# A change to a kernel

A Trainium2 kernel in raw Bass. Each change is traced through the code before it is run; then its result is given, and at the end why.

## The inputs

From the reference program:

~~~python
D_MODEL = 1024
BATCH = 1
SEQ = 512
DEPTH = 2
N_MIXERS = 2
MIX_WIDTH = D_MODEL
X_WIDTH = D_MODEL // 4
N_X_HEADS = 4
X_HEAD_DIM = X_WIDTH // N_X_HEADS
SEQ_MIX_WIDTH = MIX_WIDTH - X_WIDTH
LIN_HEAD_DIM = 128
N_LIN_HEADS = SEQ_MIX_WIDTH // LIN_HEAD_DIM
CONV_WIDTH = 4
CHUNK = 64
SB_HEAD_DIM = 64
N_SB_HEADS = SEQ_MIX_WIDTH // SB_HEAD_DIM
SB_BLOCK = 128
N_MEM = 256
D_FF = 4 * D_MODEL
EPS = 1e-6
N_A_LAYERS = (DEPTH + 1) // 2
N_B_LAYERS = DEPTH // 2
IN_A = 4 * SEQ_MIX_WIDTH + 2 * N_LIN_HEADS + X_WIDTH
IN_B = 3 * SEQ_MIX_WIDTH + X_WIDTH
DEPTH_2 = 1
MEM_LEN = 256
POOL_WIDTH = D_MODEL // 2
POOL_WINDOWS = (2, 4, 8, 16)
POOL_GROUPS = len(POOL_WINDOWS)
POOL_GROUP_WIDTH = POOL_WIDTH // POOL_GROUPS
DIFF_HEADS = 4
DIFF_HEAD_DIM = 64
DIFF_V_DIM = 2 * DIFF_HEAD_DIM
Q_WIDTH = DIFF_HEADS * 2 * DIFF_HEAD_DIM
ATTN_WIDTH = DIFF_HEADS * DIFF_V_DIM
MIX_WIDTH_2 = POOL_WIDTH + ATTN_WIDTH
Q_BLOCK = 128
ROPE_THETA = 10000.0
CROSS_HEADS = 4
NORM_EPS = 1e-6
def setup_inputs(seed=0):
    out = dict(first_inputs(seed))
    for name, value in second_inputs(seed + 1).items():
        if name != "x":
            out[name + "_2"] = value
    return out
def setup_inputs(seed=0):
    import zlib
    import numpy as np
    out = dict(_drawn_inputs(seed))
    spreads = {}
    factors = {'mem_norm': 3.485,
     'dt_bias_a': 8.0,
     'g_mix_2': 8.0,
     'pool_scale_2': 8.0,
     'lambda_q1_2': 8.0,
     'lambda_k1_2': 8.0,
     'lambda_q2_2': 4.113,
     'lambda_k2_2': 8.0,
     'g_subln_2': 34.511,
     'g_cross_2': 8.0,
     'g_mem_2': 8.0,
     'g_mlp_2': 16.411,
     'g_final_2': 8.03}
    for name, (base, spread) in spreads.items():
        noise = np.random.default_rng([zlib.crc32(name.encode()), seed]).standard_normal(out[name].shape)
        drawn = base * np.exp(spread * noise) if base else spread * noise
        out[name] = jnp.asarray(drawn.astype(out[name].dtype))
    for name, factor in factors.items():
        out[name] = (out[name] * factor).astype(out[name].dtype)
    return out
~~~

## The kernel

This version passes the check below. Parts that the changes do not touch are left out, as marked.

~~~python
import numpy as np
import concourse.bass as bass
from concourse import mybir
from contextlib import ExitStack
F32 = mybir.dt.float32
F32R = mybir.dt.float32r
ALU = mybir.AluOpType
ACT = mybir.ActivationFunctionType
AX = mybir.AxisListType
P = 128
S = 512
D = 1024
KD = D // P
NB = S // P
MEM = 256
MB = MEM // P
W = 768
NT = W // P
H_LIN = 6
UC = 256
# ... lines 21 to 31 left out
U0, NU, KIND = {}, {}, []
for _name, _n, _kind in PHASES:
    U0[_name], NU[_name] = len(KIND), _n
# ... lines 35 to 56 left out
NCON = _at
SB_OFF = [0, 512, 1024, 896]
SB_WID = [512, 384, 256, 128]
SB_ALL = 1280
# ... lines 61 to 74 left out
def program(nc, ws, xt_in, memt_in, memt2_in, par_in, con_in, rope_in, rcnt_in, out):
    ctx = ExitStack()
    with ctx:
        def sb(name, shape, dt=F32, scope=ctx, align=32):
            return scope.enter_context(nc.sbuf_tensor(name, shape, dt, align_bytes=align))
        sems = {}
# ... lines 81 to 84 left out
        RSC = sb("RSC", [P, NB])
        EPST = sb("EPST", [P, 1])
        ONE1 = sb("ONE1", [P, 1])
        WARM = sb("WARM", [P, 1])
        MST = sb("MST", [P, 2, 4, NB])
# ... lines 90 to 95 left out
        XT = sb("XT", [P, KD, S])
# ... lines 97 to 99 left out
        Y = sb("Y", [P, KD, S])
# ... lines 101 to 108 left out
        PS = ctx.enter_context(nc.psum_tensor("PS", [P, 8, 512], F32))
        PSF = PS[:, :, :].rearrange("p b n -> p (b n)")
        def con(name, width=P):
            return CON[:, CCOL[name]:CCOL[name] + width]
# ... lines 113 to 126 left out
            CX = sb("CX", [P, 2, S], scope=sc)
            BGT = sb("BGT", [12, S], scope=sc)
            SMALL = sb("SMALL", [P, 8, 24], scope=sc)
            RQK = sb("RQK", [P, 2 * NT, NB], scope=sc)
# ... lines 131 to 141 left out
        with ExitStack() as sc:
            QKB = sb("QKB", [P, 2 * NT, S], scope=sc)
            QB, KB = QKB[:, 0:NT, :], QKB[:, NT:2 * NT, :]
            MO = sb("MO", [P, 2, S], scope=sc)
            VB = sb("VB", [P, NT, NB, P], scope=sc)
            MQB = sb("MQB", [P, 2, S], scope=sc)
            TAIL = sb("TAIL", [P, 2, 640], scope=sc)
            ABUF = sb("ABUF", [P, SB_ALL], scope=sc)
        with ExitStack() as sc:
# ... lines 151 to 156 left out
            LAM = sb("LAM", [P, 8], scope=sc)
            PA = sb("PA", [P, 2, 16 + S], scope=sc)
            DST = sb("DST", [P, 5, 4 * NB], scope=sc)
            DMX = sb("DMX", [P, 2, 2, NB], scope=sc)
# ... lines 161 to 164 left out
        with ExitStack() as sc:
            CQ = sb("CQ", [P, KD, S], scope=sc)
            CQ_END = sb("CQ_END", [P, 4, S], scope=sc)
            CK = sb("CK", [P, KD, MEM], scope=sc)
            CV = sb("CV", [P, MB, D], scope=sc)
        YF = Y[:, :, :].rearrange("p k n -> p (k n)")
        CONV_IN = [YF[:, 0:515], YF[:, 520:1035]]
        CONV_ACC = [YF[:, 1040:1552], YF[:, 1560:2072]]
        HALF = [YF[:, 512 * e:512 * e + 512] for e in range(2)]
        HALFT = [YF[:, 1024 + 512 * e:1536 + 512 * e] for e in range(2)]
        PROB = [YF[:, 1024 * e:1024 * e + 1024] for e in range(2)]
        PROBT = [YF[:, 2048 + 1024 * e:3072 + 1024 * e] for e in range(2)]
        SP = [YF[:, SB_ALL * e:SB_ALL * (e + 1)] for e in range(2)]
        AW = [ABUF[:, :], YF[:, 2 * SB_ALL:3 * SB_ALL]]
        DP0 = [YF[:, SB_ALL * e:SB_ALL * (e + 1)] for e in range(2)]
        DP1 = YF[:, 2 * SB_ALL:3 * SB_ALL]
# ... lines 181 to 212 left out
        def emptied(kind, u, j, i=None, step=0):
            return lin(EMPTIED[kind][u] + j + 1, 2 * step, i)
# ... lines 215 to 228 left out
        def mlp_tiles(L):
# ... lines 230 to 238 stand in the diff
        def diagonals(ap):
            return ap.rearrange("p (i x n) -> p x i n", i=2, x=5)[:, 3:5, :, :]
        def sb_at(h, i):
            return (5 * h + i, 3 + h, 8 + h)[max(i - 2, 0)] * P
        block = ctx.enter_context(nc.Block())
        @block.sync
        def _(sp):
            for k in range(0, KD, 2):
                sp.dma_start(STG[0][:, k:k + 2, :].rearrange("p k n -> p (k n)"),
                             ws[0, :, k * UC:(k + 2) * UC]).then_inc(sems[f"first{k // 2}"], 16)
# ... lines 249 to 306 left out
            pool.wait_ge(sems["emptied_dve"], emptied("dve", U0["B.mlp"] + 31, 1))
# ... lines 308 to 311 left out
            pool.wait_ge(sems["ma_out"], 16)
# ... lines 313 to 318 left out
        def _(pe):
            I_ = con("ident")
            def mm(o, l, r, start, stop, **kw):
                return pe.matmul(o, l, r, start=start, stop=stop, **kw)
# ... lines 323 to 343 left out
            def wait_bank(u, j, i=None, step=0):
                if u >= 2:
                    kind = KIND[u - 2]
                    pe.wait_ge(sems[f"emptied_{kind}"], emptied(kind, u - 2, j, i, step))
# ... lines 348 to 395 left out
            def memory_rows(u, xh, xl, split=None):
                s = u % 2
                if u == 0:
                    for k in range(KD):
# ... lines 400 to 404 left out
                        for t in range(MB):
                            bank = early_bank(0, t)
# ... lines 407 to 415 left out
                for t in range(MB):
                    if not early:
                        wait_bank(u, t)
                    bank = early_bank(u, t) if early else PS[:, 2 * s + t, 0:UC]
                    xs = slice(t * P, (t + 1) * P)
                    for k in range(KD):
                        if split is not None and t == 0:
                            pe.wait_ge(sems["hl"], split_done(split, k))
                        mm(bank, xh[:, k, xs], WH[s][:, k, :], k == 0, False)
                        mm(bank, xl[:, k, xs], WH[s][:, k, :], False, False)
                        last = mm(bank, xh[:, k, xs], WL[s][:, k, :], False, k == KD - 1)
                    last.then_inc(sems["tile"], 1)
            def value_rows(u, beside):
# ... lines 429 to 437 stand in the diff
                        mm(bank, HL[:, k, xs], WH[s][:, k, :], False, False)
                        last = mm(bank, HH[:, k, xs], WL[s][:, k, :], False, k == KD - 1)
                        if t % 2 and k == KD - 1:
# ... lines 441 to 447 stand in the diff
                        pe.wait_ge(sems["ma_exp"], 2 * (8 * a + i))
                    else:
                        ready()
                    for b in range(2):
                        last = mm(PS[:, sbank, b * MEM:(b + 1) * MEM], blk(q(h), 2 * half + b), k(h), True, True)
                    last.then_inc(sems["ma_s"], 1)
                def turn(i):
                    pe.wait_ge(sems["ma_p"], 8 * a + i + 1)
                    if i:
                        pe.wait_ge(sems["ma_out"], 8 * a + i)
# ... lines 458 to 462 left out
                def weigh(i):
                    h = i // 2
                    pe.wait_ge(sems["ma_pt"], 8 * a + i + 1)
# ... lines 466 to 480 left out
                def scores(h):
                    e = h % 2
                    if h >= 2:
                        pe.wait_ge(sems["ma_exp"], 4 * (8 + h - 1))
                    for b in range(NB):
                        for c in range(chunks):
                            last = mm(PSF[:, (4 * e) * 512 + b * MEM:(4 * e) * 512 + (b + 1) * MEM], blk(q(h, c), b), k(h, c),
                                      c == 0, c == chunks - 1)
                    last.then_inc(sems["ma_s"], 1)
                def turn(h):
                    e = h % 2
                    pe.wait_ge(sems["ma_p"], 16 + h + 1)
                    if h >= 2:
                        pe.wait_ge(sems["ma_out"], 16 + h - 1)
# ... lines 495 to 501 left out
                    pe.wait_ge(sems["ma_pt"], 16 + h + 1)
# ... lines 503 to 520 left out
                        pe.wait_ge(sems["emptied_dve"], emptied("dve", U0[name] + r, j))
# ... lines 522 to 549 left out
            def delta_net():
                def per(n, k, e, g):
                    return lin(2 * (k - 1) + e + 1, 2 * n, g)
                with pe.Fori(0, H_LIN // 2) as g:
# ... lines 554 to 627 left out
                    for e in range(2):
                        pe.wait_ge(sems["ors"], per(1, 1, e, g))
                        for b in range(NB):
                            last = mm(PS[:, 4 * e, b * P:(b + 1) * P], ORT[e][:, 1, b:b + 1].to_broadcast([P, P]), I_, True, True)
# ... lines 632 to 672 stand in the diff
                                  skip_group_check=True)
                    last.then_inc(sems["sb_rc"], 1)
                def apply(n):
                    e, g, c = n % 2, n // 2, n % 2
                    pe.wait_ge(sems["sb_cap"], n + 1)
                    if c == 0 and g >= 2:
                        pe.wait_ge(sems["hl"], split_done("B.mix", g))
                    for i, (t, j) in enumerate(SB_BLOCKS[c]):
                        for h in range(2):
# ... lines 682 to 695 stand in the diff
                if t:
                    pe.wait_ge(sems["rope_sin"], t)
                x = (QC if t < 4 else KC)[:, t % 4, :]
                mm(PS[:, 7, :], con("swap"), x, True, True).then_inc(sems["rope_mm"], 1)
# ... lines 700 to 713 left out
            def layer_c_mixer():
                def scores(h, c):
                    pe.wait_ge(sems["df_exp"], 8 * (h - 1) + 4 * c + 4)
                    for b in (3, 2, 0, 1):
                        o = 1536 * c + DF_OFF[b]
                        last = mm(PSF[:, o:o + DF_WID[b]], QC[64 * c:64 * c + 64, h, b * P:(b + 1) * P],
                                  KC[64 * c:64 * c + 64, h, 0:DF_WID[b]], True, True)
                    last.then_inc(sems["df_s"], 1)
# ... lines 722 to 740 left out
                pe.wait_ge(sems["emptied_dve"], emptied("dve", U0["C.gate"] + 3, 1))
# ... lines 742 to 783 left out
                pe.wait_ge(sems["emptied_act"], emptied("act", U0["AB"[L] + ".mem"], 1))
# ... lines 785 to 805 left out
                    last.then_inc(sems["l2ss"], 1)
                if n == 0:
                    pe.wait_ge(sems["emptied_dve"], emptied("dve", U0["A.bg"], 1))
# ... lines 809 to 818 left out
                                     lambda: pe.wait_ge(sems["emptied_dve"], emptied("dve", U0["A.memq"], 1)))
            for r in range(NU["A.gate"]):
                product(U0["A.gate"] + r, None, 0, HH, HL, between=lambda: beside_gate(2 * r),
                        beside=lambda n: memory_a(16 * r + n))
                beside_gate(2 * r + 1)
            pe.wait_ge(sems["emptied_dve"], emptied("dve", U0["A.gate"] + 2, 1))
# ... lines 825 to 829 left out
            projection("B.qk", split="B.in", norm="B.in")
            projection("B.memq")
            memory_b = memory_beside(1, lambda h: MQB[(h % 2) * 64:(h % 2) * 64 + 64, h // 2, :],
# ... lines 833 to 840 stand in the diff
            mlp(1)
            finish_post("B.post2")
            projection("C.u", split="C.in", norm="C.in")
            projection("C.qk")
# ... lines 845 to 855 left out
                    pe.wait_ge(sems["emptied_act"], emptied("act", U0["C.mem"] + 2 * pr + 1, 1))
# ... lines 857 to 866 left out
            pe.wait_ge(sems["emptied_dve"], emptied("dve", U0["C.cq"] + 3, 1))
# ... lines 868 to 873 left out
        def _(act):
            def A(o, i, f, **kw):
                return act.activation(o, i, f, **kw)
            def split_hi(u, i=None, step=0):
                s = u % 2
                act.wait_ge(sems[f"load{s}"], lin(16 * (u // 2 + s), 8 * step, i))
                if u >= 2:
                    act.wait_ge(sems["tile"], lin(2 * u - 2, 2 * step, i))
                A(WH[s][:, :, :], STG[s][:, :, :], ACT.Copy).then_inc(sems["hi"], 1)
# ... lines 883 to 902 left out
            def units(name, norm=None, evac=None, behind=None, post=None):
                def fn(u, i, step):
                    first = u == U0[name] and i is None
                    if norm and first:
                        root(norm)
                        if u + 2 < UNITS:
                            split_hi(u + 2)
                        factor(norm)
                    if evac:
                        for j in range(2):
                            evac(u, i, step, j)
                    if post and u == U0[name] + NU[name] - 1:
                        root(post)
                    if not (norm and first) and u + 2 < UNITS:
                        split_hi(u + 2, i, step)
                    if behind:
                        behind(u - U0[name])
                run_phase(act, name, fn)
# ... lines 921 to 927 left out
                    A(dst(t), PS[:, 2 * (u % 2) + t, 0:UC], ACT.Copy, scale=RSC[:, t:t + 1]).then_inc(sems["emptied_act"], 1)
# ... lines 929 to 936 left out
                    act.wait_ge(sems["emptied_dve"], emptied("dve", u, j, i, step))
# ... lines 938 to 958 left out
                        act.wait_ge(sems["emptied_dve"], emptied("dve", ub + 28 + r, k % 2))
# ... lines 960 to 965 left out
            def out_tile(name, sums):
                def evac(u, i, step, j):
                    k = 2 * (u - U0[name]) + j
                    act.wait_ge(sems["tile"], 2 * u + j + 1)
                    bank = PS[:, 2 * (u % 2) + j, :]
                    square(sums, k, bank)
                    A(Y[:, k, :], bank, ACT.Copy).then_inc(sems["emptied_act"], 1)
                return evac
# ... lines 974 to 980 stand in the diff
                for b in range(2):
                    A(HALF[e][:, b * MEM:(b + 1) * MEM], PS[:, sbank, b * MEM:(b + 1) * MEM], ACT.Exp, scale=64 ** -0.5,
                      bias=MST[:, e, 1, b:b + 1], accum_out=MST[:, e, 2, b:b + 1]).then_inc(sems["ma_exp"], 1)
            def half_turned(a, i):
# ... lines 985 to 1001 stand in the diff
                    act.wait_ge(sems["ma_nm"], 16 + h + 1)
                    if h >= 2:
                        act.wait_ge(sems["ma_tr"], 16 + h - 1)
                    for b in range(NB):
                        A(PROB[e][:, b * MEM:(b + 1) * MEM], PSF[:, 2048 * e + b * MEM:2048 * e + (b + 1) * MEM], ACT.Exp,
                          scale=scale, bias=MST[:, e, 1, b:b + 1], accum_out=MST[:, e, 2, b:b + 1]).then_inc(sems["ma_exp"], 1)
# ... lines 1008 to 1012 left out
                    A(PROBT[e], PSF[:, 2048 * e + 1024:2048 * e + 2048], ACT.Copy).then_inc(sems["ma_pt"], 1)
# ... lines 1014 to 1018 left out
                    last.then_inc(sems["ma_out"], 1)
# ... lines 1020 to 1028 left out
            def mix_hi(q, k, src):
                A(HH[:, k, :], src, ACT.Copy).then_inc(sems["hh"], 1)
            def delta_net():
                def per(n, k, e, g):
                    return lin(2 * (k - 1) + e + 1, 2 * n, g)
                with act.Fori(0, H_LIN // 2) as g:
# ... lines 1035 to 1043 left out
                    for lv in range(1, 7):
                        for e in range(2):
# ... lines 1046 to 1048 left out
                            A(YT[e], PS[:, 4 * e + 1, :], ACT.Copy).then_inc(sems["lv_yc"], 1)
# ... lines 1050 to 1052 left out
                    for e in range(2):
                        act.wait_ge(sems["ow"], per(1, 1, e, g))
                        A(ORT[e][:, 0, :], ORT[e][:, 0, :], ACT.Sqrt, scale=1.0 / P)\
                            .then_inc(sems["ort"], 1)
                    for e in range(2):
                        act.wait_ge(sems["obc"], per(1, 1, e, g))
# ... lines 1059 to 1087 stand in the diff
                A(HH[:, g, :], PS[:, SB_OUT[g % 2], :], ACT.Copy).then_inc(sems["hh"], 1)
            def values(name, dst):
                def fn(r):
                    for j in range(2):
                        t = 2 * r + j
                        act.wait_ge(sems["vtr"], VIDX[name] + t + 1)
                        A(dst[:, t, :, :].rearrange("p b n -> p (b n)"), PS[:, 5 + t % 2, :], ACT.Copy).then_inc(sems["vrow"], 1)
# ... lines 1095 to 1130 left out
                      scale=RSC[:, t:t + 1]).then_inc(sems["emptied_act"], 1)
# ... lines 1132 to 1152 left out
                act.wait_ge(sems["emptied_dve"], emptied("dve", u, j, i, step))
# ... lines 1154 to 1166 left out
            def square_qk(t):
                if t >= 4:
                    act.wait_ge(sems["l2ss"], t - 3)
                elif t == 0:
                    act.wait_ge(sems["ss"], 2)
                act.wait_ge(sems["silu"], t + 1)
                A(SQ[:, t % 4, :], QKV[:, t, :], ACT.Square).then_inc(sems["l2sq"], 1)
            def decays_1():
                act.wait_ge(sems["bg"], 1)
                A(sm[1], par("a_log", 0, 24), ACT.Exp).then_inc(sems["sc_act"], 1)
                A(sm[5], BG[:, 0:6, :].rearrange("p h b -> p (h b)"), ACT.Exp, scale=-1.0).then_inc(sems["sc_act"], 1)
                act.wait_ge(sems["sc_dve"], 2)
                A(sm[2], sm[2], ACT.Exp, scale=-1.0).then_inc(sems["sc_act"], 1)
                act.wait_ge(sems["sc_act"], 3)
                A(sm[2], sm[2], ACT.Ln, bias=ONE1[:, 0:1]).then_inc(sems["sc_act"], 1)
            def decays_2():
                act.wait_ge(sems["gc_mm"], 1)
                gc = PS[:, 5, 64:88].rearrange("p (h b) -> p h b", b=NB)
                gl = PS[:, 5, 96:120].rearrange("p (h b) -> p h b", b=NB)
                A(SC[:, :, 4, :], gc, ACT.Copy).then_inc(sems["sc_act"], 1)
                A(sm[7], PS[:, 5, 64:88], ACT.Exp).then_inc(sems["sc_act"], 1)
# ... lines 1188 to 1216 stand in the diff
                A(GATES[:, t, :], TMP[t // 3][t % 3][:, :], ACT.Silu).then_inc(sems["gate_silu"], 1)
            act.wait_ge(sems["gate_silu"], NT)
            delta_net()
            for k in range(KD):
                if k < NT:
                    act.wait_ge(sems["gated"], k + 1)
                elif k == NT:
                    act.wait_ge(sems["ma_out"], 8)
# ... lines 1225 to 1230 left out
            units("B.qk", norm="B.in")
            units("B.memq")
            def value_tiles(r, j):
                u = U0["B.v"] + r
# ... lines 1235 to 1258 stand in the diff
            operand("B.mlp", "B.mlp", XT, "pre_mlp1", lambda k: x_new("B.post", k), used=U0["B.mlp"])
            mlp(1)
            operand("C.in", "C.in", XT, "g_mix", lambda k: x_new("B.post2", k), used=U0["C.u"])
            units("C.u", norm="C.in")
            units("C.qk")
            value_units("C.v", VC)
            def gate_sig(u, i, step, j):
                k = 2 * (u - U0["C.gate"]) + j
                act.wait_ge(sems["emptied_dve"], emptied("dve", u, j))
# ... lines 1268 to 1319 left out
                            lambda k: act.wait_ge(sems["emptied_dve"], emptied("dve", U0["C.out"] + k // 2, k % 2)),
# ... lines 1321 to 1329 left out
            act.wait_ge(sems["ma_out"], 20)
# ... lines 1331 to 1339 left out
        def _(dve):
# ... lines 1341 to 1344 left out
            def split_lo(u, i=None, step=0):
                s = u % 2
                dve.wait_ge(sems["hi"], lin(u + 1, step, i))
                tt(WL[s][:, :, :], STG[s][:, :, :], WH[s][:, :, :].bitcast(F32), ALU.subtract).then_inc(sems["lo"], 1)
# ... lines 1349 to 1356 left out
            def units(name, norm=None, evac=None, behind=None, post=False):
                def fn(u, i, step):
                    first = u == U0[name] and i is None
                    if norm and first:
                        invert(norm)
                        split_lo(u + 2)
                        dve.wait_ge(sems["rs"], copies_done(norm))
                    if evac:
                        for j in range(2):
                            dve.wait_ge(sems["tile"], lin(2 * u + j + 1, 2 * step, i))
                            evac(u, i, step, j)
                    if not (norm and first) and u + 2 < UNITS and not (post and u == U0[name] + NU[name] - 1):
                        split_lo(u + 2, i, step)
                    if behind:
                        behind(u - U0[name])
                run_phase(dve, name, fn)
# ... lines 1373 to 1376 left out
                    tt(o, PS[:, 2 * (u % 2) + j, :], RS[:, :], ALU.mult).then_inc(sems["emptied_dve"], 1)
# ... lines 1378 to 1381 left out
                    tt(dst[:, k, :], dst[:, k, :], PS[:, 2 * (u % 2) + j, :], ALU.add).then_inc(sems["emptied_dve"], 1)
# ... lines 1383 to 1392 left out
                    stt(RR[:, t % 2, :], bank, 0.0, RS[:, :], ALU.max, ALU.mult).then_inc(sems["emptied_dve"], 1)
                    dve.wait_ge(sems["emptied_dve"], emptied("dve", u, j, i, step))
# ... lines 1395 to 1400 left out
                    tt(dst[:, t, :], dst[:, t, :], PS[:, 2 * (u % 2) + j, :], ALU.add).then_inc(sems["emptied_dve"], 1)
# ... lines 1402 to 1426 left out
            def post_and_operand(post, gain, q, gain_in, u_next):
# ... lines 1428 to 1430 left out
                    dve.wait_ge(sems["emptied_act"], emptied("act", U0[post[0] + ".out"] + 3, 1))
# ... lines 1432 to 1443 left out
                split_lo(u_next)
# ... lines 1445 to 1451 stand in the diff
            def half_normalise(a, i):
                e, n = i % 2, 8 * a + i
                dve.wait_ge(sems["ma_exp"], 2 * n + 2)
                dve.reciprocal(MST[:, e, 3, 0:2], MST[:, e, 2, 0:2]).then_inc(sems["ma_ri"], 1)
                dve.wait_ge(sems["ma_ri"], n + 1)
                p = HALF[e].rearrange("p (b m) -> p b m", b=2)
                tt(p, p, MST[:, e, 3, 0:2].unsqueeze(2).to_broadcast([P, 2, MEM]), ALU.mult).then_inc(sems["ma_p"], 1)
            def memory_half(a, i):
                half_normalise(a, i)
                if i + 1 < 8:
                    half_top(a, i + 1)
# ... lines 1463 to 1474 left out
                    dve.wait_ge(sems["ma_exp"], 4 * n - 28)
                    dve.reciprocal(MST[:, e, 3, :], MST[:, e, 2, :]).then_inc(sems["ma_ri"], 1)
                    dve.wait_ge(sems["ma_ri"], n + 1)
                    p = PROB[e].rearrange("p (b m) -> p b m", b=NB)
                    tt(p, p, MST[:, e, 3, :].unsqueeze(2).to_broadcast([P, NB, MEM]), ALU.mult).then_inc(sems["ma_p"], 1)
# ... lines 1480 to 1485 left out
            def mix_lo(q, n, src, k=None):
                k = n if k is None else k
                dve.wait_ge(sems["hh"], split_done(q, n))
                tt(HL[:, k, :], src, HH[:, k, :].bitcast(F32), ALU.subtract).then_inc(sems["hl"], 1)
# ... lines 1490 to 1574 left out
            def stick_breaking():
                def softplus(n):
                    e, c = n % 2, n % 2
                    dve.wait_ge(sems["sb_l"], n + 1)
# ... lines 1579 to 1588 left out
                        tt(tail[:, :, 0, :], five[:, :, 1, :], tail[:, :, 1, :], ALU.add).then_inc(sems["sb_t"], 1)
# ... lines 1590 to 1605 stand in the diff
                    t = 2 * (u - U0[name]) + j
                    if t >= 2:
                        dve.wait_ge(sems["vtr"], VIDX[name] + t - 1)
                    tt(Y[:, t % 2, :], PS[:, 2 * (u % 2) + j, :], RS[:, :], ALU.mult).then_inc(sems["emptied_dve"], 1)
# ... lines 1610 to 1635 left out
                tt(CONV_IN[j][:, 3:3 + S], PS[:, 2 * (u % 2) + j, :], RS[:, :], ALU.mult).then_inc(sems["emptied_dve"], 1)
# ... lines 1637 to 1652 left out
                    tt(BGT[:, :], PS[0:12, 2 * (u % 2), :], RS[0:12, :], ALU.mult).then_inc(sems["emptied_dve"], 2)
# ... lines 1654 to 1661 left out
            def decays_1():
                dve.wait_ge(sems["bg_tr"], 1)
                dve.tensor_copy(BG[:, :, :], PS[:, 5, 0:48].rearrange("p (b h) -> p h b", b=NB)).then_inc(sems["bg"], 1)
                dve.wait_ge(sems["bg"], 1)
                sc(tt(sm[0], BG[:, 6:12, :].rearrange("p h b -> p (h b)"), par("dt", 0, 24), ALU.add))
                sc(stt(sm[2], sm[0], -1.0, sm[0], ALU.mult, ALU.max))
                dve.wait_ge(sems["sc_act"], 4)
                sc(stt(sm[3], sm[0], 0.0, sm[2], ALU.max, ALU.add))
                sc(stt(SC[:, :, 0, :], hb(sm[3]), -1.0, hb(sm[1]), ALU.mult, ALU.mult))
                sc(dve.tensor_scalar(sm[5], sm[5], 1.0, None, ALU.add))
                sc(dve.reciprocal(SC[:, :, 1, :], hb(sm[5])))
            def decays_2():
                dve.wait_ge(sems["sc_act"], 7)
                sc(tt(hb(sm[0]), hb(PS[:, 5, 96:120]), SC[:, :, 4, :], ALU.subtract))
                sc(tt(SC[:, :, 5, :], SC[:, :, 1, :], hb(sm[7]), ALU.mult))
                dve.wait_ge(sems["l2rt"], 1)
                sc(stt(SC[:, :, 3, :], RQK[:, 0:6, :], P * P * EPS, RQK[:, 0:6, :], ALU.mult, ALU.mult))
                sc(dve.reciprocal(SC[:, :, 2, :], RQK[:, 6:12, :]))
                dve.wait_ge(sems["sc_act"], 8)
            def gate_tile(u, i, step, j):
# ... lines 1682 to 1702 stand in the diff
                    tt(QKV[:, t, :], QKV[:, t, :], GATES[:, t, :], ALU.mult).then_inc(sems["gated"], 1)
            apply_gates()
            for k in range(KD):
                mix_lo("A.mix", k, QKV[:, k, :] if k < NT else CX[:, k - NT, :])
# ... lines 1707 to 1710 left out
            def qk_tile(u, i, step, j):
# ... lines 1712 to 1716 left out
                stt(o, PS[:, 2 * (u % 2) + j, :], 64 ** -0.5 if t < NT else 1.0, RS[:, :], ALU.mult, ALU.mult)\
                    .then_inc(sems["emptied_dve"], 1)
# ... lines 1719 to 1731 stand in the diff
            mlp(1)
            post_and_operand("B.post2", "post_mlp1", "C.in", "g_mix", U0["C.u"] + 1)
            for n in range(2):
                dve.tensor_tensor_reduce(out=PA[:, n, 64:128], in0=par(("lq1", "lq2")[n], 0, 64), in1=par(("lk1", "lk2")[n], 0, 64),
                                         scale=1.0, scalar=0.0, op0=ALU.mult, op1=ALU.add, accum_out=LAM[:, n:n + 1])\
# ... lines 1737 to 1739 left out
            def pool_windows(g):
# ... lines 1741 to 1745 left out
                    dve.wait_ge(sems["emptied_dve"], emptied("dve", U0["C.u"] + 1, 1))
                else:
                    dve.wait_ge(sems["pool_z"], g)
                for lv in range(g + 1):
                    dve.wait_ge(sems["pool_s"], before + lv)
                    dst = PA[:, lv % 2, :]
# ... lines 1752 to 1922 left out
    con = np.zeros((P, NCON), f)
# ... lines 1924 to 1954 left out
~~~

## The check

Each version is built for the chip and then run in the instruction-level simulator with its race detector on. The run must end, and the outputs must be finite and agree with the reference within bounds. A version can fail by a data race, a semaphore race, a deadlock, NaN or inf, wrong values, a read of memory that it has not written, or a refusal by the build. The simulator fills memory that was never written with NaN and refuses most reads of bytes that still belong to an earlier tile.

## Change 1, to the kernel above

~~~diff
--- before.py
+++ after.py
@@ -230,9 +230,12 @@
             return (UPH, UPL, HH, HL) if L == 2 else (HH, HL, UPH, UPL)
         POSTS = ["A.post", "A.post2", "B.post", "B.post2"]
         VIDX = {"C.v": 0}
-        MEM_BANKS = (4, 7)
-        GATE_PLACES = {"scores": 1, "turn": 7, "weigh": 9, "every": 5}
-        VALUE_PLACES = {"scores": 4, "turn": 15, "weigh": 19, "every": 10}
+        MEM_BANKS = ((4, 7), (3, 7))
+        GATE_PLACES = {"scores": 0, "turn": 8, "weigh": 12, "every": 5}
+        VALUE_PLACES = {"scores": 1, "turn": 16, "weigh": 24, "every": 10}
+        STICK_PLACE = 62
+        def value_bank(p):
+            return (p + 2) % 3
         SB_BLOCKS = (((3, 0), (3, 1), (3, 2), (3, 3), (0, 0)), ((2, 0), (2, 1), (1, 0), (2, 2), (1, 1)))
         SB_BASE = (2048, 0)
         SB_OUT = (7, 3)
@@ -429,9 +432,14 @@
                 s, r = u % 2, u - U0["B.v"]
                 pe.wait_ge(sems["lo"], u + 1)
                 for t in range(NB):
-                    if t % 2 == 0:
-                        wait_bank(u, t // 2)
-                    bank = PS[:, 2 * s + t // 2, (t % 2) * UC:(t % 2 + 1) * UC]
+                    p = 2 * r + t // 2
+                    if t % 2 == 0 and p == 0:
+                        pe.wait_ge(sems["emptied_dve"], emptied("dve", U0["B.qk"] + 5, 0))
+                    elif t % 2 == 0 and p < 3:
+                        pe.wait_ge(sems["emptied_dve"], emptied("dve", U0["B.memq"], p - 1))
+                    elif t % 2 == 0:
+                        pe.wait_ge(sems["emptied_act"], emptied("act", U0["B.v"] + (p - 3) // 2, (p - 3) % 2))
+                    bank = PS[:, value_bank(p), (t % 2) * UC:(t % 2 + 1) * UC]
                     xs = slice(t * P, (t + 1) * P)
                     for k in range(KD):
                         mm(bank, HH[:, k, xs], WH[s][:, k, :], k == 0, False)
@@ -441,7 +449,7 @@
                             last.then_inc(sems["tile"], 1)
                         beside(32 * r + 8 * t + k)
             def memory_beside(a, q, k, v, places, ready):
-                sbank, tbank = MEM_BANKS
+                sbank, tbank = MEM_BANKS[a]
                 def scores(i):
                     h, half = i // 2, i % 2
                     if i:
@@ -632,41 +640,39 @@
                         last.then_inc(sems["obc"], 1)
                     for e in range(2):
                         pe.wait_ge(sems["o_done"], per(1, 1, e, g))
+            def stick_block(n, h, i, count=1):
+                o = SB_BASE[n % 2] + sb_at(h, i)
+                return PSF[:, o:o + count * P]
+            def stick_scores(n):
+                g, c = n // 2, n % 2
+                if n >= 2:
+                    pe.wait_ge(sems["sb_a"], n - 1)
+                elif n == 1:
+                    pe.wait_ge(sems["emptied_act"], emptied("act", U0["B.v"] + 2, 1))
+                for x, h, i in ((0, 0, 4), (1, 1, 0), (2, 0, 0), (3, 1, 1), (4, 0, 1), (5, 1, 2), (6, 0, 2), (7, 1, 3),
+                                (8, 0, 3), (9, 1, 4)):
+                    t, j = SB_BLOCKS[c][i]
+                    hs = slice(64 * h, 64 * h + 64)
+                    if x == 9:
+                        pe.wait_ge(sems["sb_half"], n + 1)
+                    last = mm(stick_block(n, h, i), KB[hs, g, j * P:(j + 1) * P], QB[hs, g, t * P:(t + 1) * P], x < 3, False,
+                              skip_group_check=True)
+                    if x == 0:
+                        last.then_inc(sems["sb_half"], 1)
+                last.then_inc(sems["sb_z"], 1)
             def stick_breaking():
-                def block(n, h, i, count=1):
-                    o = SB_BASE[n % 2] + sb_at(h, i)
-                    return PSF[:, o:o + count * P]
-                def scores(n):
-                    g, c = n // 2, n % 2
-                    if n >= 2:
-                        pe.wait_ge(sems["sb_a"], n - 1)
-                    elif n == 0:
-                        pe.wait_ge(sems["ma_exp"], 32)
-                    else:
-                        pe.wait_ge(sems["emptied_act"], emptied("act", U0["B.v"] + 2, 1))
-                    for x, h, i in ((0, 0, 4), (1, 1, 0), (2, 0, 0), (3, 1, 1), (4, 0, 1), (5, 1, 2), (6, 0, 2), (7, 1, 3),
-                                    (8, 0, 3), (9, 1, 4)):
-                        t, j = SB_BLOCKS[c][i]
-                        hs = slice(64 * h, 64 * h + 64)
-                        if x == 9:
-                            pe.wait_ge(sems["sb_half"], n + 1)
-                        last = mm(block(n, h, i), KB[hs, g, j * P:(j + 1) * P], QB[hs, g, t * P:(t + 1) * P], x < 3, False,
-                                  skip_group_check=True)
-                        if x == 0:
-                            last.then_inc(sems["sb_half"], 1)
-                    last.then_inc(sems["sb_z"], 1)
                 def tails(n):
                     e, c = n % 2, n % 2
                     pe.wait_ge(sems["sb_t"], n + 1)
                     for h in range(2):
                         if c == 0:
-                            mm(block(n, h, 0, 2), con("neg_ones"), TAIL[:, e, 256 * h:256 * h + 256], False, False,
+                            mm(stick_block(n, h, 0, 2), con("neg_ones"), TAIL[:, e, 256 * h:256 * h + 256], False, False,
                                skip_group_check=True)
-                            mm(block(n, h, 2), con("neg_ones"), SP[e][:, sb_at(h, 3):sb_at(h, 3) + P], False, False, skip_group_check=True)
+                            mm(stick_block(n, h, 2), con("neg_ones"), SP[e][:, sb_at(h, 3):sb_at(h, 3) + P], False, False, skip_group_check=True)
                         else:
-                            mm(block(n, h, 0), con("neg_ones"), TAIL[:, e, 256 * h:256 * h + P], False, False,
+                            mm(stick_block(n, h, 0), con("neg_ones"), TAIL[:, e, 256 * h:256 * h + P], False, False,
                                skip_group_check=True)
-                            mm(block(n, h, 1, 2), con("neg_ones"), diagonals(SP[e])[:, h, :, :], False, False,
+                            mm(stick_block(n, h, 1, 2), con("neg_ones"), diagonals(SP[e])[:, h, :, :], False, False,
                                skip_group_check=True)
                     for o, w in ((0, 512), (512, 512), (1024, 256)):
                         last = mm(PSF[:, SB_BASE[e] + o:SB_BASE[e] + o + w], con("neg_tri"), SP[e][:, o:o + w], False, True,
@@ -682,14 +688,13 @@
                             last = mm(PS[64 * h:64 * h + 64, SB_OUT[g % 2], t * P:(t + 1) * P], VB[:, g, j, 64 * h:64 * h + 64],
                                       AW[e][:, sb_at(h, i):sb_at(h, i) + P], i == 0 and c == 0, j == t, skip_group_check=True)
                     last.then_inc(sems["sb_o"], 1)
-                scores(0)
-                scores(1)
+                stick_scores(1)
                 for n in range(12):
                     tails(n)
                     if n:
                         apply(n - 1)
                     if n + 2 < 12:
-                        scores(n + 2)
+                        stick_scores(n + 2)
                 apply(11)
             def rope_swap(t):
                 pe.wait_ge(sems["emptied_dve"], emptied("dve", U0["C.qk"] + t // 2, t % 2))
@@ -833,8 +838,12 @@
                                      lambda h: KT_MEM[1][(h % 2) * 64:(h % 2) * 64 + 64, h // 2, :],
                                      lambda h, m: V_MEM[1][:, m, h * 64:h * 64 + 64], VALUE_PLACES,
                                      lambda: pe.wait_ge(sems["emptied_dve"], emptied("dve", U0["B.memq"], 1)))
+            def beside_values(n):
+                memory_b(n)
+                if n == STICK_PLACE:
+                    stick_scores(0)
             for r in range(NU["B.v"]):
-                value_rows(U0["B.v"] + r, memory_b)
+                value_rows(U0["B.v"] + r, beside_values)
             stick_breaking()
             projection("B.out", split="B.mix", order=(6, 7, 0, 1, 2, 3, 4, 5))
             finish_post("B.post")
@@ -974,7 +983,7 @@
             def x_new(name, k):
                 act.wait_ge(sems["x_new"], 8 * POSTS.index(name) + k + 1)
             def half_soft(a, i):
-                sbank, e = MEM_BANKS[0], i % 2
+                sbank, e = MEM_BANKS[a][0], i % 2
                 act.wait_ge(sems["ma_nm"], 8 * a + i + 1)
                 if i >= 2:
                     act.wait_ge(sems["ma_tr"], 8 * a + i - 1)
@@ -985,17 +994,20 @@
                 act.wait_ge(sems["ma_tr"], 8 * a + i + 1)
                 if i >= 2:
                     act.wait_ge(sems["ma_o"], 8 * a + i - 1)
-                A(HALFT[i % 2], PS[:, MEM_BANKS[1], :], ACT.Copy).then_inc(sems["ma_pt"], 1)
+                A(HALFT[i % 2], PS[:, MEM_BANKS[a][1], :], ACT.Copy).then_inc(sems["ma_pt"], 1)
             def half_result(a, i, dst):
                 h = i // 2
                 act.wait_ge(sems["ma_o"], 8 * a + i + 1)
                 A(dst[64 * (h % 2):64 * (h % 2) + 64, h // 2, (i % 2) * MEM:(i % 2 + 1) * MEM],
-                  PS[64 * (h % 2):64 * (h % 2) + 64, MEM_BANKS[1], 0:MEM], ACT.Copy).then_inc(sems["ma_out"], 1)
-            def memory_half(a, i, dst):
-                half_turned(a, i)
-                if i + 1 < 8:
-                    half_soft(a, i + 1)
-                half_result(a, i, dst)
+                  PS[64 * (h % 2):64 * (h % 2) + 64, MEM_BANKS[a][1], 0:MEM], ACT.Copy).then_inc(sems["ma_out"], 1)
+            def memory_halves(a, dst, beside):
+                half_soft(a, 0)
+                for i in range(8):
+                    if i < 7:
+                        half_soft(a, i + 1)
+                    half_turned(a, i)
+                    beside(i)
+                    half_result(a, i, dst)
             def cross_attention(dst, scale):
                 def soft(h):
                     e = h % 2
@@ -1059,29 +1071,39 @@
                         A(BT[e], PS[:, 4 * e, :], ACT.Copy).then_inc(sems["obs"], 1)
                     for e in range(2):
                         act.wait_ge(sems["o_done"], per(1, 1, e, g))
+            def stick_size(n):
+                e = n % 2
+                act.wait_ge(sems["sb_z"], n + 1)
+                if n >= 2:
+                    act.wait_ge(sems["sb_rc"], n - 1)
+                A(SP[e], PSF[:, SB_BASE[e]:SB_BASE[e] + SB_ALL], ACT.Abs).then_inc(sems["sb_az"], 1)
+            def stick_exp(n):
+                act.wait_ge(sems["sb_az"], n + 1)
+                A(SP[n % 2], SP[n % 2], ACT.Exp, scale=-1.0).then_inc(sems["sb_e"], 1)
+            def stick_log(n):
+                act.wait_ge(sems["sb_e"], n + 1)
+                A(SP[n % 2], SP[n % 2], ACT.Ln, bias=ONE1[:, 0:1]).then_inc(sems["sb_l"], 1)
             def stick_breaking():
-                def logs(n):
-                    e = n % 2
-                    act.wait_ge(sems["sb_z"], n + 1)
-                    if n >= 2:
-                        act.wait_ge(sems["sb_rc"], n - 1)
-                    A(SP[e], PSF[:, SB_BASE[e]:SB_BASE[e] + SB_ALL], ACT.Abs).then_inc(sems["sb_az"], 1)
-                    act.wait_ge(sems["sb_az"], n + 1)
-                    A(SP[e], SP[e], ACT.Exp, scale=-1.0).then_inc(sems["sb_e"], 1)
-                    act.wait_ge(sems["sb_e"], n + 1)
-                    A(SP[e], SP[e], ACT.Ln, bias=ONE1[:, 0:1]).then_inc(sems["sb_l"], 1)
-                logs(0)
-                logs(1)
+                stick_size(1)
+                stick_exp(1)
+                stick_log(1)
                 for n in range(12):
                     e = n % 2
                     act.wait_ge(sems["sb_rc"], n + 1)
                     if n >= 2:
                         act.wait_ge(sems["sb_o"], n - 1)
                     A(AW[e], PSF[:, SB_BASE[e]:SB_BASE[e] + SB_ALL], ACT.Exp).then_inc(sems["sb_a"], 1)
+                    if n == 2:
+                        for k in (6, 7):
+                            mix_hi("B.mix", k, MO[:, k - NT, :])
                     if n % 2 == 1 and n >= 3:
                         pair_out(n // 2 - 1)
                     if n + 2 < 12:
-                        logs(n + 2)
+                        stick_size(n + 2)
+                        stick_exp(n + 2)
+                        stick_log(n + 2)
+                    if n == 10:
+                        split_hi(U0["B.out"] + 1)
                 pair_out(NT - 1)
             def pair_out(g):
                 act.wait_ge(sems["sb_o"], 2 * g + 2)
@@ -1188,29 +1210,25 @@
                 A(SC[:, :, 7, :], gl, ACT.Exp).then_inc(sems["sc_act"], 1)
                 act.wait_ge(sems["sc_dve"], 7)
                 A(SC[:, :, 6, :], SMALL[:, 0, :].rearrange("p (h b) -> p h b", b=NB), ACT.Exp).then_inc(sems["sc_act"], 1)
-            def within_gate(r):
-                if r == 0:
-                    half_soft(0, 0)
-                memory_half(0, 3 * r, CX)
-                memory_half(0, 3 * r + 1, CX)
-                if r < 2:
-                    square_qk(4 * r + 4)
-                    square_qk(4 * r + 5)
-                    memory_half(0, 3 * r + 2, CX)
-            def behind_gate(r):
-                if r == 0:
+            def beside_memory(i):
+                if i == 0:
+                    square_qk(4)
+                    square_qk(5)
+                elif i == 1:
                     decays_1()
-                if r < 2:
-                    square_qk(4 * r + 6)
-                    square_qk(4 * r + 7)
-                else:
-                    decays_2()
-                    act.wait_ge(sems["l2ss"], 2 * NT)
-                    A(RQK[:, :, :].rearrange("p t b -> p (t b)"), PS[:, 6, 0:48], ACT.Sqrt, bias=EPST[:, 0:1])\
-                        .then_inc(sems["l2rt"], 1)
+                elif i in (2, 5):
+                    split_hi(U0["A.gate"] + i // 2 + 1)
+                elif i in (3, 4, 6):
+                    square_qk((6, 8, 0, 10)[i - 3])
+                    square_qk((7, 9, 0, 11)[i - 3])
+            act.preload_act_table_set("natural_log_exp_and_others")
             for t in range(4):
                 square_qk(t)
-            units("A.gate", evac=lambda u, i, step, j: within_gate(u - U0["A.gate"]) if j == 0 else None, behind=behind_gate)
+            memory_halves(0, CX, beside_memory)
+            split_hi(U0["A.out"] + 1)
+            decays_2()
+            act.wait_ge(sems["l2ss"], 2 * NT)
+            A(RQK[:, :, :].rearrange("p t b -> p (t b)"), PS[:, 6, 0:48], ACT.Sqrt, bias=EPST[:, 0:1]).then_inc(sems["l2rt"], 1)
             act.wait_ge(sems["tile"], 2 * U0["A.out"])
             for t in range(NT):
                 act.wait_ge(sems["emptied_dve"], emptied("dve", U0["A.gate"] + t // 2, t % 2))
@@ -1235,24 +1253,31 @@
                 act.wait_ge(sems["tile"], 2 * u + j + 1)
                 for t in (2 * j, 2 * j + 1):
                     last = A(VB[:, 2 * r:2 * r + 2, t, :],
-                             PS[:, 2 * (u % 2) + j, (t % 2) * UC:(t % 2 + 1) * UC].rearrange("p (a n) -> p a n", a=2), ACT.Copy,
-                             scale=RSC[:, t:t + 1])
+                             PS[:, value_bank(2 * r + j), (t % 2) * UC:(t % 2 + 1) * UC].rearrange("p (a n) -> p a n", a=2),
+                             ACT.Copy, scale=RSC[:, t:t + 1])
                 last.then_inc(sems["emptied_act"], 1)
+            def beside_memory(i):
+                if i == 1:
+                    value_tiles(0, 0)
+                elif i == 2:
+                    value_tiles(0, 1)
+                elif i == 3:
+                    split_hi(U0["B.v"] + 2)
+                elif i == 4:
+                    value_tiles(1, 0)
+                elif i == 5:
+                    value_tiles(1, 1)
+                    stick_size(0)
+                elif i == 6:
+                    stick_exp(0)
+                elif i == 7:
+                    stick_log(0)
             act.preload_act_table_set("natural_log_exp_and_others")
             act.wait_ge(sems["rsc"], sums_done("B.in"))
-            half_soft(1, 0)
-            for r in range(3):
-                memory_half(1, (0, 2, 5)[r], MO)
-                value_tiles(r, 0)
-                memory_half(1, (1, 3, 6)[r], MO)
-                if r:
-                    memory_half(1, (4, 7)[r - 1], MO)
-                value_tiles(r, 1)
-                split_hi(U0["B.v"] + r + 2)
-            act.wait_ge(sems["tile"], 2 * U0["B.out"])
-            act.wait_ge(sems["ma_out"], 16)
-            for k in (6, 7):
-                mix_hi("B.mix", k, MO[:, k - NT, :])
+            memory_halves(1, MO, beside_memory)
+            value_tiles(2, 0)
+            value_tiles(2, 1)
+            split_hi(U0["B.out"])
             stick_breaking()
             A(WARM[:, :], EPST[:, :], ACT.Sqrt)
             units("B.out", evac=out_tile("B.out", "B.post"), post="B.post")
@@ -1445,7 +1470,7 @@
             def half_top(a, i):
                 e, n = i % 2, 8 * a + i
                 dve.wait_ge(sems["ma_s"], n + 1)
-                dve.tensor_reduce(MST[:, e, 0, 0:2], PS[:, MEM_BANKS[0], :].rearrange("p (b m) -> p b m", b=2), AX.X, ALU.max)\
+                dve.tensor_reduce(MST[:, e, 0, 0:2], PS[:, MEM_BANKS[a][0], :].rearrange("p (b m) -> p b m", b=2), AX.X, ALU.max)\
                     .then_inc(sems["ma_max"], 1)
                 dve.wait_ge(sems["ma_max"], n + 1)
                 dve.tensor_scalar(MST[:, e, 1, 0:2], MST[:, e, 0, 0:2], -(64 ** -0.5), None, ALU.mult).then_inc(sems["ma_nm"], 1)
@@ -1590,16 +1615,21 @@
                     else:
                         tt(tail[:, :, 0, :], five[:, :, 1, :], d[:, :, 0, :], ALU.add).then_inc(sems["sb_t"], 1)
                 softplus(0)
+                split_lo(U0["B.out"])
                 softplus(1)
                 for n in range(12):
                     e, g = n % 2, n // 2
                     dve.wait_ge(sems["sb_a"], n + 1)
                     d = diagonals(AW[e])
                     tt(d, d, both("cap"), ALU.min).then_inc(sems["sb_cap"], 1)
+                    if n == 2:
+                        for q, k in enumerate((6, 7)):
+                            mix_lo("B.mix", q, MO[:, k - NT, :], k)
                     if n % 2 == 1 and n >= 3:
                         mix_lo("B.mix", g + 1, PS[:, SB_OUT[(g - 1) % 2], :], g - 1)
                     if n + 2 < 12:
                         softplus(n + 2)
+                split_lo(U0["B.out"] + 1)
                 mix_lo("B.mix", NT + 1, PS[:, SB_OUT[(NT - 1) % 2], :], NT - 1)
             def vstage(name):
                 def evac(u, i, step, j):
@@ -1682,21 +1712,17 @@
                 t = 2 * (u - U0["A.gate"]) + j
                 dve.wait_ge(sems["tile"], 2 * u + j + 1)
                 tt(TMP[t // 3][t % 3][:, :], PS[:, 2 * (u % 2) + j, :], RS[:, :], ALU.mult).then_inc(sems["emptied_dve"], 1)
-            def memory_gate(r):
-                if r == 0:
-                    half_top(0, 0)
-                for i in range(3 * r, min(3 * r + 3, 8)):
-                    memory_half(0, i)
+            half_top(0, 0)
             for r in range(NU["A.gate"]):
                 u = U0["A.gate"] + r
-                memory_gate(r)
+                for i in ((0, 1, 2, 3), (4, 5, 6), (7,))[r]:
+                    memory_half(0, i)
+                    if i == 1:
+                        decays_1()
                 gate_tile(u, None, 0, 0)
                 gate_tile(u, None, 0, 1)
                 split_lo(u + 2)
-                if r == 0:
-                    decays_1()
-                elif r == 2:
-                    decays_2()
+            decays_2()
             delta_net()
             def apply_gates():
                 for t in range(NT):
@@ -1719,13 +1745,10 @@
             units("B.qk", norm="B.in", evac=qk_tile)
             units("B.memq", evac=scaled_to(lambda t: MQB[:, t, :], "B.memq"))
             half_top(1, 0)
-            for r in range(3):
-                for i in ((0, 1), (2, 3, 4), (5, 6, 7))[r]:
-                    memory_half(1, i)
-                split_lo(U0["B.v"] + r + 2)
-            dve.wait_ge(sems["tile"], 2 * U0["B.out"])
-            for n, k in enumerate((6, 7)):
-                mix_lo("B.mix", n, MO[:, k - NT, :], k)
+            for i in range(8):
+                memory_half(1, i)
+                if i == 3:
+                    split_lo(U0["B.v"] + 2)
             stick_breaking()
             units("B.out", post=True)
             post_and_operand("B.post", "post_mix1", "B.mlp", "pre_mlp1", U0["B.mlp"] + 1)
~~~

### Trace

1. Hunks in order.
 - Constants: `MEM_BANKS` becomes ((4,7),(3,7)), the place tables change, and `STICK_PLACE` = 62 and `value_bank` (banks 0 to 2) are new.
 - PE `value_rows`: new bank and new `emptied_*` waits.
 - PE: `stick_scores` is lifted out, its `ma_exp` 32 wait for n = 0 is gone, and it is called at place 62.
 - ACT: `memory_half` becomes `memory_halves` with a `beside` hook.
 - ACT stick-breaking: `logs` is split into `stick_size`, `stick_exp` and `stick_log`, touching SP and PS banks 4 to 6 for n = 0.
 - ACT layer A: `decays_1`, most of the `square_qk` calls and two of the `split_hi` calls are placed inside `beside_memory`.
 - ACT layer B: value tiles and the stick pieces for n = 0 go inside `beside_memory`.
 - DVE: `half_top` bank, split_lo/mix_lo order, and layer A and B loop order.

2. Layer A places. Scores(i) sit at 5i, turn(i) at 8+5i, weigh(i) at 12+5i. The last is weigh(7) at 47, and three units of 16 places give 0..47. Can PE and DVE block each other? DVE runs halves 0 to 3 before gate tile 0. Half 3 ends with `half_top(0, 4)`, which needs `ma_s` 5 from place 20, in unit 1. Unit 2 is the first that needs gate 0 emptied, and it starts at place 32. DVE passes first. Halves 4 to 6 end with `half_top(0, 7)`, scores at place 35 in unit 2; A.out needs gate 1 emptied later. No cycle.

3. Layer A weights. `split_hi` for i = 2 takes U0+2, for i = 5 takes U0+3, and after the halves A.out+1. DVE splits U0+2, U0+3, U0+4 in that order, so `hi` stays in sequence. For i = 2 the `tile` wait needs unit 0 complete, and ACT is already past turn(2) at place 18. The closing line is `act.wait_ge(sems["tile"], lin(2 * u - 2, 2 * step, i))`.

4. Squares and decays in layer A. (6,8,0,10)[i-3] gives tiles 6,7 at i=3, 8,9 at i=4, 10,11 at i=6, after 4,5 at i=0; the order of `l2sq` holds. `decays_1` on DVE comes after half 1, on ACT at i = 1 after `half_soft(0, 2)`, whose `ma_nm` 3 DVE produced in half 1. DVE's wait on `sc_act` 4 is met by ACT's four increments, which need `sc_dve` 2, given before it. `beside_gate` is left out, so its own waits cannot be read.

5. B value banks. p runs 0..5 with banks 2,0,1,2,0,1. p=0 waits B.qk+5 tile 0, p=1 and 2 wait B.memq tiles 0 and 1, p=3..5 wait ACT's emptying of p-3. ACT reads `value_bank(2 * r + j)`, the same bank. Memory uses 3 and 7, so the eight banks are divided as 0-2 values, 3 and 7 memory, 4-6 for stick n = 0 (`SB_BASE[0]` = 2048, width 1280: floats 2048 to 3327). In PSUM the early start finds free banks: whatever used bank 4 to 6 before (B.qk, B.memq) was emptied by DVE before PE passed p=0 to 2 or `ready`.

6. `stick_scores(1)` writes bank 0 to 2. It waits emptied_act for B.v+2 tile 1, which is ACT's last value tile, so banks 0 to 2 are free. The bank-3 use by SB_OUT comes in a later `apply`, for pair 1. Closed by `U0["B.v"] + 2, 1`.

7. Does `stick_scores(0)` at place 62 block PE? It needs `sb_half` 1, from its own first matmul, and Q and K are already in QKB. It passes. Scores(6) is at 61, turn(5) at 66, weigh(4) at 64, turn(6) at 76, turn(7) at 86, weigh(7) at 94; 96 places exist. So at 62 the memory attention still has halves 4 to 7 open.

8. Now the SBUF side of the early stick work. `stick_size(0)` runs `A(SP[e], PSF[...], ACT.Abs)` with SP[0] = `YF[:, 0:1280]`. Memory halves use `HALF = [YF[:, 512 * e:512 * e + 512] ...]`, columns 0:512 and 512:1024, and HALFT[0] = columns 1024:1536. SP[0] covers both HALF buffers and half of HALFT[0]. Who still uses them at that moment?

9. ACT order in `memory_halves` at i = 5: `half_soft(a, 6)` writes exp values of half 6 into HALF[0] (columns 0:512), `half_turned(a, 5)` writes HALFT[1], then `beside(5)` calls `value_tiles(1, 1)` and `stick_size(0)`. The waits in `stick_size(0)` are only `sb_z` >= 1, and the `sb_rc` wait is skipped since n < 2. So SP[0] columns 0:512 are overwritten while half 6 is live: DVE's `half_normalise(1, 6)` waits `ma_exp` 2*14+2 = 30, then reads and writes HALF[0], and PE's turn(6) at place 76 waits `ma_p` 15 and then transposes it.

10. Is there a wait that orders DVE's half 6 before `stick_size(0)`? The value tile waits `tile`, reached when p = 3 ends at place 63, and `half_turned(1, 5)` waits `ma_tr` 14, given by turn(5), which waits `ma_p` 14, normalise of half 5. Neither reaches `ma_p` 15. `sb_z` comes from PE at place 62, before turn(6). Hence nothing orders the ACT write with DVE's read-modify-write of columns 0:512. The opposite order is also open: DVE may start on `ma_exp` 30 well before the Abs finishes. The big picture skill page says engines run in parallel unless a semaphore stands between them.

11. Could a wait that went away have closed it? The old PE line `pe.wait_ge(sems["ma_exp"], 32)` for n = 0, and `act.wait_ge(sems["ma_out"], 16)` before `stick_breaking()`, stood there, but what kept SP[0] after all halves was `logs(0)` behind all the `memory_half` calls on ACT, the last of which waits `ma_o` 16. The two waits and that order are gone. Further on, `half_soft(1, 7)` at i = 6 writes HALF[1], columns 512:1024, over SP[0], and `half_turned(1, 6)` writes HALFT[0] over columns 1024:1280; `stick_exp(0)` then works on mixed bytes. So even with a lucky order the values of the attention and of the stick block are spoiled. Lines 181 to 212 are left out, but SP, HALF and HALFT are printed, and the changed code indexes them only by parity.

12. DVE side. `softplus(0)` comes after all halves, waiting `sb_l` 1, so it adds no cycle. MO's `mix_hi` moves to n == 2, after all halves on ACT; DVE's `mix_lo` waits `hh`. The order k = 6,7 first fits `split_done("B.mix", g)` waits. Nothing else is found there.

13. Weighing. The SP[0] against HALF[0] overlap is met on every schedule, with no semaphore between ACT's Abs and DVE's normalise of half 6. No earlier hang shows in the printed lines. The wrong values would follow, but the race detector should meet the unordered accesses first. The forecast is a data race in SBUF.

Verdict before the run: it fails with a data race (chance of passing: 4 in 100).

### Result

The version failed with a data race.

~~~text
RaceCondition: Single-core race (core 0)
WRITE(Y) without proper synchronization with prior op WRITE(Y) which is DVE instruction #679, but this WRITE is only synchronized with DVE instructions through #677.
Prior Instruction I-11572 : DVE TensorTensor wait:S[ma_ri]>=15 out=[dt.float32@Y_set:[[4096, 128], [1, 512]]] in=[dt.float32@Y_set:[[4096, 128], [1, 512]], dt.float32@MST_set+12:[[32, 128], [1, 2], [0, 256]]] op=AluOpType.mult  update:S[ma_p]++1
Current Instruction I-9306 : ACT Activation wait:S[sb_z]>=1 out=[dt.float32@Y_set:[[4096, 128], [1, 1280]]] in=[dt.float32@PS_set+2048:[[4096, 128], [1, 1280]], 0, 1, 0] func=ActivationFunctionType.Abs  update:S[sb_az]++1
~~~

## Trying a fix

Steps 8 to 10 found this fault. I-11572 is DVE's multiply on Y columns 0:512 behind `ma_ri` 15, half 6 of `half_normalise(1, 6)`; I-9306 is the Abs of `stick_size(0)` on columns 0:1280 behind `sb_z` 1. `SP[0]` needs columns outside 0:2048; `AW[1]` can trade places.

~~~diff
--- before.py
+++ after.py
@@ -175,6 +175,6 @@
         PROB = [YF[:, 1024 * e:1024 * e + 1024] for e in range(2)]
         PROBT = [YF[:, 2048 + 1024 * e:3072 + 1024 * e] for e in range(2)]
-        SP = [YF[:, SB_ALL * e:SB_ALL * (e + 1)] for e in range(2)]
-        AW = [ABUF[:, :], YF[:, 2 * SB_ALL:3 * SB_ALL]]
+        SP = [YF[:, SB_ALL * (2 - e):SB_ALL * (3 - e)] for e in range(2)]
+        AW = [ABUF[:, :], YF[:, 0:SB_ALL]]
         DP0 = [YF[:, SB_ALL * e:SB_ALL * (e + 1)] for e in range(2)]
         DP1 = YF[:, 2 * SB_ALL:3 * SB_ALL]
~~~

`SP[0]` becomes columns 2560:3840, clear of every HALF and HALFT buffer, so the early Abs, Exp and Ln stay. `SP[1]` keeps 1280:2560, and `AW[1]` takes 0:1280; both are first written after ACT has waited for `ma_o` 16, when the halves are over. The three 1280-column views remain disjoint. The risk is a left-out user of the high columns, or a hidden fault in banks 4 to 6 or in the new order. Chance of passing: 84 in 100.

The patched version passed the check.

The run confirms that `SP[0]` at 2560:3840 keeps the early stick block clear of the memory halves. The patched version was not run on a chip. The patch cures the fault by trading `SP[0]` and `AW[1]`; it adds no wait and gives up none of the change's overlap. That no left-out line uses those columns while the stick blocks do was likely, a guess which the pass supports under this check alone. No other printed place shows the same slip.

## Why change 1 failed

The rule comes from the Trainium skill's big picture page: engines run in parallel unless a semaphore orders them. Before the change, `logs(0)` followed all eight `memory_half` calls on ACT, and the last `half_result` waited on `ma_o` 16, which PE reaches only after the normalised halves are consumed.

A chip would be harmed too (not run), since later `half_soft` and `half_turned` writes also land inside the old `SP[0]`.

The trace in hindsight. The forecast was right. Steps 8 to 10 decided it.

Step 5 is false where it says "whatever used bank 4 to 6 before (B.qk, B.memq)". `qk_tile` reads `PS[:, 2 * (u % 2) + j, :]`, so the tiles of B.qk use banks 0 to 3. The last users of banks 4 to 6 before `stick_scores(0)` are not fully printed.

The failing run confirms the race with DVE. It does not separately settle the later overwrites of step 11, which follow from ACT's printed order. Step 2 left `beside_gate` out of its deadlock check, and step 12 rested on the unprinted `split_done`. The patched version, which differs only in `SP` and `AW`, passes with both as they were.

To carry over. When a stage is moved to run beside another that it used to follow, list the column range of every scratch view it reads or writes and compare it with the views still live at that point, including views carved from one shared tensor. Where two overlap and at least one access is a write, the accesses must be ordered, or one view must move.
